# A change to a kernel

A Trainium2 kernel in raw Bass. Each change is traced through the code before it is run; then its result is given, and at the end why.

## The inputs

From the reference program:

~~~python
D_MODEL = 2048
BATCH = 1
SEQ = 512
DEPTH = 1
N_MIXERS = 3
HEAD_DIM = 64
N_HEADS = D_MODEL // HEAD_DIM
BRANCH = N_HEADS * HEAD_DIM
N_KV_A = N_HEADS // 8
KV_A = N_KV_A * HEAD_DIM
WINDOW = 128
BLOCK = 128
NORM_EPS = 1e-6
NEG = -1e30
A_COLS = BRANCH + 2 * KV_A + BRANCH
B_COLS = 4 * BRANCH
C_COLS = 4 * BRANCH + N_HEADS
DEPTH_2 = 2
MEM_TOKENS = 256
EPS = 1e-6
ROPE_THETA = 10000.0
Q_BLOCK = 128
MLA_HEADS = D_MODEL // 256
QK_NOPE_DIM = 128
QK_ROPE_DIM = 64
QK_HEAD_DIM = QK_NOPE_DIM + QK_ROPE_DIM
V_HEAD_DIM = 128
Q_LORA_RANK = D_MODEL // 4
KV_LORA_RANK = D_MODEL // 8
MLA_WIDTH = MLA_HEADS * V_HEAD_DIM
CONV_WIDTH = D_MODEL // 4
CONV_K = 3
MEM_HEADS = 4
MEM_HEAD_DIM = D_MODEL // 16
MEM_WIDTH = MEM_HEADS * MEM_HEAD_DIM
MIX_WIDTH = MLA_WIDTH + CONV_WIDTH + MEM_WIDTH
IN_SPLITS = (Q_LORA_RANK, KV_LORA_RANK, QK_ROPE_DIM, CONV_WIDTH, CONV_WIDTH, CONV_WIDTH, MEM_WIDTH, MIX_WIDTH)
_drawn_inputs = setup_inputs
def setup_inputs(seed=0):
    out = dict(first_inputs(seed))
    for name, value in second_inputs(seed + 1).items():
        if name != "x":
            out[name + "_2"] = value
    return out
def setup_inputs(seed=0):
    import zlib
    import numpy as np
    out = dict(_drawn_inputs(seed))
    spreads = {}
    factors = {'q_norm_g_2': 8.0, 'kv_norm_g_2': 8.0, 'mem_norm_g_2': 8.0, 'post_norm_g_2': 3.068}
    for name, (base, spread) in spreads.items():
        noise = np.random.default_rng([zlib.crc32(name.encode()), seed]).standard_normal(out[name].shape)
        drawn = base * np.exp(spread * noise) if base else spread * noise
        out[name] = __import__('jax').numpy.asarray(drawn.astype(out[name].dtype))
    for name, factor in factors.items():
        out[name] = (out[name] * factor).astype(out[name].dtype)
    return out
~~~

## The kernel

This version passes the check below. Parts that the changes do not touch are left out, as marked.

~~~python
def build(nc, xT, memT, mem, pos, gains, gain_row, sinks, consts, window, w1, w2, out):
    from contextlib import ExitStack
    import numpy as np
    import concourse.bass as bass
    from concourse import mybir
    F32, F32R, I32 = mybir.dt.float32, mybir.dt.float32r, mybir.dt.int32
    ACT = mybir.ActivationFunctionType
    ALU = mybir.AluOpType
    AX = mybir.AxisListType
    P = 128
    D, S, MEM = 2048, 512, 256
    KT, TB, MB = D // P, S // P, MEM // P
# ... lines 13 to 18 left out
    LAYERS, MLA, MH, CT = 2, 8, 4, 4
# ... lines 20 to 33 left out
    IDENT, ONES, SLOPE, FREQ, PHASE, SIGN, C_COLS = 0, 128, 256, 288, 289, 290, 291
# ... lines 35 to 46 left out
        memory = p // N2 + (p % N2 >= QL)
# ... lines 48 to 54 left out
    X_PARTS = (slice(0, 2), slice(2, 4), slice(4, 8), slice(8, 12), slice(12, 16))
    FIRST = (slice(0, 512), slice(512, 1024), slice(1024, 2048))
    POSTN, PREN, QN, KVN = 2, 3, 4, 5
    def norm_no(l, which):
        return l * 4 + which
    SQ_LAYER = KT + KT + QRT + KVRT
    QUADS, BLK = P // 32, 32
    SEEN = 2 * TB - 1
    T1 = QUADS * 2 * SEEN * BLK
    ODD = KT // 2
# ... lines 65 to 72 left out
    def sq_no(l, which):
        return l * SQ_LAYER + (0, KT, 2 * KT, 2 * KT + QRT, SQ_LAYER)[which - 2]
    def loads_of(l, w):
        slot = w % XR
        return slot, l * len(range(slot, ODD, XR)) + (w // XR + 1)
# ... lines 78 to 80 left out
        .rearrange("l p c -> p l c")
    ctx = ExitStack()
    with ctx:
        free = [(nc.sbuf_base + 63) // 64 * 64]
        def sb(name, cols, dt=F32, at=None):
            if at is None:
                at = free[0]
                free[0] += (cols * 4 + 63) // 64 * 64
            return nc.alloc_sbuf_tensor_at(name, [P, cols], dt, offset=at)
        raw = [sb(f"raw{s}", CW) for s in range(2)]
        hi = [sb(f"hi{s}", CW, F32R) for s in range(2)]
        lo = [sb(f"lo{s}", CW, F32R) for s in range(2)]
        h_hi, h_lo = sb("h_hi", KT * S, F32R), sb("h_lo", KT * S, F32R)
        g0 = free[0]
        g = sb("g", KT * S)
        m0 = free[0]
        m_hi, m_lo = sb("m_hi", KT * MEM, F32R), sb("m_lo", KT * MEM, F32R)
# ... lines 98 to 108 stand in the diff
        sqacc, sq = sb("sqacc", S), sb("sq", 2 * S)
# ... lines 110 to 116 stand in the diff
        win = sb("win", TB * 256, at=m1 + 12288)
        memrow1 = sb("memrow1", D, at=m1 + 2048)
        memrow0, sqx = sb("memrow0", D, at=a0 + 8192), sb("sqx", 4 * S, at=a0)
        kt = sb("kt", 2 * S, at=a0)
        x_rows, x_piece = sb("x_rows", TB * D, at=m0), [sb(f"x_piece{n}", 4 * S, at=a0 + 8192 * n) for n in range(2)]
        prob_m = sb("prob_m", TB * MEM, at=m0 + 12288)
        qn_lo, kn_lo = sb("qn_lo", S, F32R, at=m0 + 12288), sb("kn_lo", S, F32R, at=m0 + 14336)
        qn_hi, kn_hi = sb("qn_hi", S, F32R, at=m1), sb("kn_hi", S, F32R, at=m1 + 2048)
        pt2, pt2_low = sb("pt2", TB * S, at=m0 + 12288), sb("pt2_low", TB * S, F32R, at=m0 + 12288)
        l_lo = sb("l_lo", (QRT + KVRT) * S, F32R, at=m1 + 4096)
        kr_lo, rot = sb("kr_lo", S, F32R, at=a0), sb("rot", S, at=a0 + 2048)
        k_hi, k_lo = sb("k_hi", 640, F32R, at=a0), sb("k_lo", 640, F32R, at=a0 + 2560)
        vcur, q1 = sb("vcur", 512, at=a0 + 5120), sb("q1", 2 * S, F32R, at=a0 + 7168)
        k_lo_all = sb("k_lo_all", 2 * S, F32R, at=a0 + 11264)
        htmp, xr = sb("htmp", HT * S, at=m0 + 12288), sb("xr", 2 * XR * S, at=a0)
        u = sb("u", S + 2, at=a0 + 4096)
        qacc, rxx = sb("qacc", S, at=a0 + 4096), sb("rxx", S, at=m1)
        qm_hi, qm_lo = sb("qm_hi", S, F32R, at=m1), sb("qm_lo", S, F32R, at=m1 + 2048)
        mv, mk = sb("mv", MB * 512, at=a0 + 8192), sb("mk", MH * MEM, at=a0 + 12288)
        mv_lo, mk_lo = sb("mv_lo", MB * 512, F32R, at=a0 + 8192), sb("mk_lo", MH * MEM, F32R, at=a0 + 12288)
# ... lines 137 to 145 left out
        ident, ones = cst[:, IDENT:IDENT + P], cst[:, ONES:ONES + P]
        ms, r, nt, half = st[:, 0:4], st[:, 4:8], st[:, 8:12], st[:, 12:16]
        mx, nm, ls, es, rl = (st[:, 16 + 8 * i:24 + 8 * i] for i in range(5))
        ss, r_rows = st[:, 56:58], st[:, 58:62]
        ssq, tot = st[:, 80:96], st[:, 96:100]
        r_sq, r_scale, r_minus = (st[:, 64 + 4 * i:68 + 4 * i] for i in range(3))
        acc = [ctx.enter_context(nc.psum_tensor(f"acc{s}", [P, 512], F32)) for s in range(2)]
        ov = [ctx.enter_context(nc.psum_tensor(f"ov{s}", [P, 512], F32)) for s in range(2)]
        sc = ctx.enter_context(nc.psum_tensor("sc", [P, 2048], F32))
        def bank(b, n=512, off=0):
            return sc[:, 512 * b + off:512 * b + off + n]
        def tile(t, n=S):
            return slice(t * n, (t + 1) * n) if isinstance(t, int) else bass.ds(t * n, n)
        last_sums = [[bank(b) for b in range(TB)], (acc[0][:, :], ov[1][:, :], acc[1][:, :], ov[0][:, :])]
# ... lines 160 to 172 left out
        def sem(name):
            return ctx.enter_context(nc.semaphore(name))
# ... lines 175 to 187 left out
        x_squared, x_added = sem("x_squared"), sem("x_added")
        diag_done, r_done, norm_link, half_set = (sem(n) for n in ("diag_done", "r_done", "norm_link", "half_set"))
# ... lines 190 to 217 left out
        def _(sp):
# ... lines 219 to 223 left out
            def load_x(c):
                part = slice(X_PARTS[c].start * S, X_PARTS[c].stop * S)
                sp.dma_start(g[:, part], xT[:, part]).then_inc(x_in[c], 16)
# ... lines 227 to 239 left out
            sp.dma_start(cst[:, :], consts).then_inc(consts_in, 16)
# ... lines 241 to 320 left out
            for n in range(2 * TB):
                part = tile(n, D // 2)
                sp.wait_ge(row_ready, n + 1)
                sp.dma_start(out[:, part], g[:, part]).then_inc(out_stored, 16)
            sp.wait_ge(out_stored, 2 * TB * 16)
        @block.gpsimd
        def _(pool):
# ... lines 328 to 377 left out
            for l in range(LAYERS):
                pool.wait_ge(y_hi_done, l * KT + KT)
                settle()
                if l == 0:
                    pool.dma_start(posi[:, :], pos.partition_broadcast(P)).then_inc(pos_in, 16)
                pool.dma_start(area[:, :], memT).then_inc(memory_in, 16)
                add_squares(sqacc, sq_no(l, POSTN), KT)
                root(norm_no(l, POSTN))
                root(norm_no(l, PREN))
                add_squares(qacc, sq_no(l, QN), QRT)
                root(norm_no(l, QN))
                add_first_squares(qacc, sq_no(l, KVN))
                root(norm_no(l, KVN))
# ... lines 391 to 399 left out
            for b in range(TB):
                pool.wait_ge(ms_done, norm_no(LAYERS, POSTN) + b + 1)
                pool.tensor_tensor(r[:, b:b + 1], ms[:, b:b + 1], half[:, b:b + 1], ALU.pow).then_inc(rs_done, 1)
        @block.tensor
        def _(pe):
# ... lines 405 to 438 left out
            def features_first():
                c, d, lag = chunk1(0), chunk1(1), 4
                def wait_piece(ch, k):
                    for n, part in enumerate(FIRST[:2]):
                        if k * P == part.start:
# ... lines 444 to 486 left out
                ins.then_inc(chunk_done, 1)
            def rows_low_last(c, tiles, to, x_hi, x_lo, n, meanwhile):
                pe.wait_ge(hi_done, c.n + 1)
                cols = CW // tiles
                for low_ in range(2):
                    if low_:
                        pe.wait_ge(lo_done, c.n + 1)
                    for b in range(n // P):
                        for pause, other in meanwhile:
                            if (low_, b) == pause:
                                other()
                        for j in range(tiles):
                            w, x = tile(j, cols), slice(j * n + b * P, j * n + (b + 1) * P)
                            if low_:
                                ins = pe.matmul(to(b), x_hi[:, x], lo[c.slot][:, w], start=False, stop=False)
                            else:
# ... lines 503 to 521 stand in the diff
            rows(chunk1(3), KT // 2, KT // 2, lambda b: bank(b, 256), h_hi, h_lo, S, ((1, lambda: spread(0, ov[0][:, :])),))
            def scores_first(i):
                pe.wait_ge(q_split, i + 1)
                pe.wait_ge(kcur_done, i * 3 + 3)
                for b in range(TB):
                    for par in range(2):
                        to = bank(2 * par + b // 2, 256, b % 2 * 256)
                        q, k = tile(par * TB + b, P), slice(b * P, b * P + 256)
                        pe.matmul(to, q1[:, q], k_hi[:, k], start=True, stop=False)
                        ins = pe.matmul(to, q1[:, q], k_lo[:, k], start=False, stop=True)
                ins.then_inc(scores1, 1)
            def values_first(i):
                pe.wait_ge(pt1_in, i * (QUADS * 16) + QUADS * 16)
                pe.wait_ge(vcur_done, i * 2 + 2)
                pe.wait_ge(y1, i + 1)
                for kb in range(TB):
                    at, n = 2 * kb * BLK, (2 if kb < TB - 1 else 1) * BLK
                    for par, rows_ in enumerate(HALVES):
                        to = ov[par][rows_, kb * P:kb * P + QUADS * n].rearrange("p (b a i) -> p a b i", a=QUADS, i=BLK)
# ... lines 541 to 545 left out
            def pair(i, first):
                features(chunk1(PAIR1, i), h_hi, h_lo,
                         meanwhile=[(9, lambda: spread(1, ov[1][:, 0:MEM], MEM, zt))] if first else [])
# ... lines 549 to 591 left out
            for l in range(LAYERS):
                out_product(l)
                def memory_keys(c, to, pause=0, meanwhile=None):
                    ch = chunk2(l, MEMORY + KEYS[c])
                    pe.wait_ge(lo_done, ch.n + 1)
                    for k in range(KT):
                        if k == pause and meanwhile is not None:
                            meanwhile()
                        w, x = tile(k, P), tile(k, MEM)
                        ins = passes(to, hi[ch.slot][:, w], lo[ch.slot][:, w], m_hi[:, x], m_lo[:, x], k == 0, k == KT - 1)
                    ins.then_inc(chunk_done, 1)
                def memory_values(c):
                    ch = chunk2(l, MEMORY + VALUES[c])
                    first, last = VALUES[c] == min(VALUES), VALUES[c] == max(VALUES)
                    pe.wait_ge(lo_done, ch.n + 1)
                    for b in range(MB):
                        for j in range(MVT[c]):
                            k = sum(MVT[:c]) + j
                            w, x = tile(j), slice(k * MEM + b * P, k * MEM + (b + 1) * P)
                            ins = passes(bank(2 + b), hi[ch.slot][:, w], lo[ch.slot][:, w], m_hi[:, x], m_lo[:, x],
                                         first and j == 0, last and j == MVT[c] - 1, True)
                    ins.then_inc(chunk_done, 1)
# ... lines 614 to 620 stand in the diff
                memory_keys(2, bank(1, MEM))
                memory_values(4)
                memory_keys(3, bank(1, MEM, MEM))
                memory_values(0)
                features_behind_x(chunk2(l, QL), chunk2(l, QL + 1), l * KT)
                features_low_last(chunk2(l, QL + 2), h_hi, h_lo)
# ... lines 627 to 643 stand in the diff
                    pe.wait_ge(mkv_lo_done, l * 2 + 1)
                    for b in range(TB):
                        q, k = tile(b, P), tile(c, MEM)
                        ins = passes(bank(b, MEM), qm_hi[:, q], qm_lo[:, q], mk_hi[:, k], mk_lo[:, k], True, True)
                    ins.then_inc(scores_m, 1)
                def turn_mem(c):
                    pe.wait_ge(probs_m, l * MH + (c + 1))
                    for b in range(TB):
                        for k in range(MB):
                            ins = pe.transpose(bank(b, P, k * P), prob_m[:, b * MEM + k * P:b * MEM + (k + 1) * P], ident)
                    ins.then_inc(turned_m, 1)
                def values_mem(c):
                    pe.wait_ge(ptm_done, l * MH + (c + 1))
                    pe.wait_ge(om_done, l * MH + (c + 1))
                    pe.wait_ge(mkv_lo_done, l * 2 + 2)
                    for k in range(MB):
                        w = slice(k * 512 + c * P, k * 512 + (c + 1) * P)
                        ins = passes(ov[0][:, :], mv_hi[:, w], mv_lo[:, w], ptm_hi[:, tile(k)], ptm_lo[:, tile(k)],
# ... lines 662 to 672 left out
                def project(c, j):
# ... lines 674 to 676 left out
                    for k in range(KVRT):
                        ins = product(c, ov[1][:, :], UK[j] + k * P, tile(k), k == 0, k == KVRT - 1)
                    return ins
                def project_pair(c):
                    for k in range(QRT):
                        product(c, bank(0), k * QW[0] + P, tile(KVRT + k), k == 0, k == QRT - 1)
                    for b in range(TB):
                        for k in range(KVRT):
                            ins = product(c, bank(1 + b // 2, 2 * P, b % 2 * 2 * P), UV + k * 2 * P,
                                          slice(k * S + b * P, k * S + (b + 1) * P), k == 0, k == KVRT - 1, True)
                    return ins
                def scores_head(no, i, j):
                    pe.wait_ge(v_done, l * (MLA // 2) + (i + 1))
                    pe.wait_ge(qk_done, no)
                    for b in range(TB):
                        q = tile(b, P)
                        passes(bank(b), qn_hi[:, q], qn_lo[:, q], kn_hi[:, :], kn_lo[:, :], True, False)
                        pe.matmul(bank(b), qr[:, q], kr_hi[:, :], start=False, stop=False)
                        pe.matmul(bank(b), qr[:, q], kr_lo[:, :], start=False, stop=True).then_inc(scores2, 1)
                def values_head(no, i, j):
                    pe.wait_ge((v_first_lo, v_second_lo)[j], l * (MLA // 2) + (i + 1))
                    pe.wait_ge(y_a, no)
                    to = ov[0][:, :].rearrange("p (h b a i) -> p a h b i", h=2, b=2, a=QUADS)
                    for k in range(TB):
                        if k % 2 == 0:
                            pe.wait_ge(pt2_lo, (no - 1) * 2 + (k // 2 + 1))
                        high_, low_ = (x[:, :].rearrange("p (a h k b i) -> p k a h b i", a=QUADS, h=2, k=TB, b=2)[:, k] for x in (pt_hi, pt2_low))
                        ins = passes(to, v_hi[:, tile(k, P)], v_lo[j][:, tile(k, P)], high_, low_, k == 0, k == TB - 1)
# ... lines 705 to 784 left out
        def _(act):
            def split(c, width=CW):
# ... lines 787 to 789 left out
                act.activation(hi[c.slot][:, 0:width], raw[c.slot][:, 0:width], ACT.Copy).then_inc(hi_done, 1)
# ... lines 791 to 795 left out
            def y_hi_tile(t):
                act.activation(h_hi[:, tile(t)], g[:, tile(t)], ACT.Copy).then_inc(y_hi_done, 1)
            act.wait_ge(gains_in, 16)
            act.activation(r_rows[:, 0:1], gn[:, 0:1], ACT.Copy)
            def split_first(s, n):
                act.wait_ge((first_in[s] + loaded[s:s + 1])[n], 16)
                act.activation(hi[s][:, FIRST[n]], raw[s][:, FIRST[n]], ACT.Copy)\
                    .then_inc(hi_first[s] if n < 2 else hi_done, 1)
            def x_squares(*pairs):
                for w in pairs:
                    if w >= 2:
                        act.wait_ge(x_added, w - 1)
                    act.activation(sqx[:, tile(w % 2, 2 * S)], g[:, tile(w, 2 * S)], ACT.Square).then_inc(x_squared, 1)
            def x_hi(part):
                act.wait_ge(x_in[X_PARTS.index(part)], 16)
                for t in range(part.start, part.stop):
                    act.activation(h_hi[:, tile(t)], g[:, tile(t)], ACT.Copy, scale=gn[:, col(PRE1 + t)]).then_inc(h_hi_done, 1)
# ... lines 813 to 833 left out
            for c in range(2):
                act.wait_ge(evacuated[chunk1(c).slot], 2)
                for j in range(2):
                    for half_ in range(2):
                        ins = act.activation(k_hi_all[HALVES[half_], tile(2 * c + j)], kt[HALVES[j], tile(c)], ACT.Copy)
                ins.then_inc(k_hi_in, 1)
            multiplied(chunk1(3))
            for b in range(TB):
                ins = act.activation(vall[:, tile(b, 256)], bank(b, 256), ACT.Copy, scale=r_rows[:, b:b + 1])
            ins.then_inc(v_in, 1)
            def q_hi(i, qc):
                act.wait_ge(evacuated[qc.slot], qc.accs + 1)
                act.wait_ge(scores1, i + 1)
                for par, half_ in enumerate(HALVES):
                    ins = act.activation(q1[half_, tile(par)], qt[half_, :], ACT.Copy)
                ins.then_inc(q_hi_done, 1)
            def exps_first(i):
                for par in range(2):
                    act.wait_ge(shift1, i * 2 + (par + 1))
                    for n in range(par * TB, par * TB + TB):
                        act.activation(prob1[:, tile(n, 256)], prob1[:, tile(n, 256)], ACT.Exp,
                                       bias=nm[:, n:n + 1], accum_out=ls[:, n:n + 1])
                    act.activation(es[:, tile(par, TB)], es[:, tile(par, TB)], ACT.Exp).then_inc(exp1, 1)
            def tanh_first(i, zc, first=False):
                act.wait_ge(evacuated[zc.slot], zc.accs + 1)
                if not first:
                    act.wait_ge(sg_done, i)
                act.activation(tz, zt[:, :], ACT.Tanh, scale=0.5).then_inc(tanh1, 1)
            def pair(i, first):
                qc, zc = chunk1(PAIR1, i), chunk1(PAIR1 + 1, i)
                split(zc)
                q_hi(i, qc)
                split(chunk1(PAIR1 + 2, i))
                exps_first(i)
# ... lines 868 to 873 stand in the diff
            split(q_b)
            q_hi(A, q_a)
            split(z_a)
            exps_first(A)
            split(z_b)
            q_hi(B, q_b)
            exps_first(B)
            split(wo_first)
            tanh_first(A, z_a)
            def early_y_hi_tiles(gates):
                act.wait_ge(h_half_read, gates)
                for t in range(EARLY):
                    y_hi_tile(t)
            def y_hi_tiles(nxt, last_ready, weights_at=KT, weights=None):
                for t in range(EARLY, KT // 2):
                    y_hi_tile(t)
                split(nxt)
# ... lines 891 to 906 left out
            def output_tile(l, t, slot, c, nxt, width=CW):
# ... lines 908 to 910 left out
                square(acc[c.slot][:, :], t + sq_no(l, POSTN), slot)
                act.activation(g[:, tile(t)], acc[c.slot][:, :], ACT.Copy).then_inc(evacuated[c.slot], 1)
            def m_hi_pair(l, w):
                act.wait_ge(m_normed, l * KT + (w * 2 + 2))
                act.activation(m_hi[:, tile(w)], area[:, tile(w)], ACT.Copy).then_inc(m_hi_done, 1)
            def output(l):
# ... lines 917 to 923 left out
                m_hi_pair(l, ODD - 1)
# ... lines 925 to 929 left out
            for l in range(LAYERS):
                output(l)
                split(chunk2(l, MEMORY + 1), MW[1])
                act.wait_ge(m_done, l * ODD + ODD)
# ... lines 934 to 936 left out
                for t in range(KT):
# ... lines 938 to 943 left out
                    act.activation(h_hi[:, tile(t)], g[:, tile(t)], ACT.Copy, scale=gn[:, col(l * GN + (GL + PRE + t))])\
                        .then_inc(h_hi_done, 1)
                    if t % 2 == 1:
# ... lines 947 to 949 left out
                        if w + XR < ODD:
                            reload_residual(l, w + XR)
                    if t == FIRST_SQUARES[1] + 2:
                        for n in range(2):
                            square(g[:, tile(FIRST_SQUARES[n])], sq_no(l, PREN) + n, n)
                for w in STORE_LAST:
                    act.dma_start(residual[:, col(l + 1), tile(w, 2 * S)], g[:, tile(w, 2 * S)]).then_inc(stored, 16)
                def latent(p, t):
                    c = chunk2(l, p)
                    multiplied(c)
                    act.activation(g[:, tile(t)], acc[c.slot][:, :], ACT.Copy).then_inc(evacuated[c.slot], 1)
                def latent_square(t, which, j):
                    c = chunk2(l, QL + j) if which == QN else chunk2(l, KVL + j)
                    act.wait_ge(evacuated[c.slot], c.accs + 1)
                    square(g[:, tile(t)], sq_no(l, which) + j, j % 2)
                def memory_keys(half_, src):
                    act.activation(mk[:, tile(half_)], src, ACT.Copy).then_inc(mk_in, 1)
# ... lines 967 to 970 left out
                for n in range(2, KT):
                    square(g[:, tile(SQUARES[n])], sq_no(l, PREN) + n, n % 2)
                memory_keys(0, ov[1][:, :])
                memory_keys(1, bank(1))
                act.activation(mv[:, :], sc[:, 1024:2048], ACT.Copy)
                latent(QL + 2, MLA + KVRT + 2)
                split(chunk2(l, KVL))
                for j in range(3):
                    latent_square(MLA + KVRT + j, QN, j)
                latent(QL + 3, MLA + KVRT + 3)
                split(chunk2(l, KVL + 1))
                latent_square(MLA + KVRT + 3, QN, 3)
                act.wait_ge(stored, (l + 1) * 16 * len(STORE_LAST))
                act.wait_ge(r_done, norm_no(l, PREN) + 1)
                act.activation(r_h, bank(1), ACT.Copy).then_inc(r_x_in, 1)
                latent(KVL, MLA)
                latent_square(MLA, KVN, 0)
                split(chunk2(l, KPE))
                latent(KVL + 1, MLA + 1)
                latent_square(MLA + 1, KVN, 1)
                def latent_hi(t, slot, count):
                    act.wait_ge(lat_normed, count)
                    act.activation(m_hi[:, tile(t)], htmp[:, tile(slot)], ACT.Copy).then_inc(lat_hi_done, 1)
# ... lines 994 to 997 left out
                for n in range(2):
                    ins = act.activation(kr_hi[64 * n:64 * n + 64, :], rot[0:64, :], ACT.Copy)
# ... lines 1000 to 1007 left out
                def turned_mem(c):
                    act.wait_ge(turned_m, l * MH + (c + 1))
                    for b in range(TB):
                        act.activation(ptm_hi[:, :].rearrange("p (k q) -> p k q", k=MB)[:, :, tile(b, P)],
                                       bank(b, MEM).rearrange("p (k q) -> p k q", k=MB), ACT.Copy).then_inc(ptm_hi_done, 1)
                for raw_, hi_ in ((mk, mk_hi), (mv, mv_hi)):
                    act.activation(hi_[:, :], raw_[:, :], ACT.Copy).then_inc(mkv_hi_done, 1)
                for c in range(MH):
# ... lines 1016 to 1020 left out
                    act.activation(qm_hi[:, :], acc[ch.slot][:, :], ACT.Copy).then_inc(qm_hi_done, 1)
# ... lines 1022 to 1024 left out
                    for b in range(TB):
                        ins = act.activation(prob_m[:, tile(b, MEM)], bank(b, MEM), ACT.Exp, scale=r_scale[:, b:b + 1],
                                             bias=nm[:, b:b + 1], accum_out=ls[:, b:b + 1])
                    ins.then_inc(exp_m, 1)
                def pt_high(no):
                    act.wait_ge(pt2_in, no * (QUADS * 16))
                    for n in range(2):
                        act.activation(keys_half(pt_hi, n), keys_half(pt2, n), ACT.Copy).then_inc(pt2_hi, 1)
                def head(i, j, first=False, last=False):
                    no = l * MLA + (i * 2 + (j + 1))
                    hc, ga, gb = (chunk2(l, HEAD + 3 * j + n, i, 6) for n in range(3))
                    def rotated():
                        if j == 0:
                            act.wait_ge(rot_link, l * MLA + (i * 2 + 2))
                        act.activation(qr[HALVES[j], :], rot[HALVES[j], :], ACT.Copy).then_inc(qr_hi_done, 1)
# ... lines 1040 to 1048 left out
                    act.activation(kn_hi[:, :], ov[1][:, :], ACT.Copy)
                    act.activation(qn_hi[:, :], acc[hc.slot][:, :], ACT.Copy).then_inc(qk_hi_done, 1)
                    if j == 0:
# ... lines 1052 to 1054 left out
                        for to, n in ((v_hi, 0), (v_raw[0], 0), (v_raw[1], 1)):
                            ins = act.activation(to[:, :].rearrange("p (k d) -> p k d", k=TB), both[:, :, n, :], ACT.Copy)
                        ins.then_inc(v_done, 1)
                    else:
                        act.activation(v_hi[:, :], v_raw[1][:, :], ACT.Copy).then_inc(v_second_hi, 1)
# ... lines 1060 to 1064 left out
                    for b in range(TB):
                        act.wait_ge(shift2, (no - 1) * TB + (b + 1))
                        act.activation(prob2[:, tile(b)], bank(b), ACT.Exp, scale=MLA_SCALE,
# ... lines 1068 to 1101 left out
        def _(dve):
            def split(c, width=CW):
                dve.wait_ge(hi_done, c.n + 1)
                dve.tensor_tensor(lo[c.slot][:, 0:width], raw[c.slot][:, 0:width], hi[c.slot][:, 0:width].bitcast(F32),
                                  ALU.subtract).then_inc(lo_done, 1)
            class Links:
                def __init__(self, sem_, start):
                    self.sem, self.start, self.n = sem_, start, 0
                def then(self, ins):
                    self.n += 1
                    ins.then_inc(self.sem, 1)
                    dve.wait_ge(self.sem, self.start + self.n)
            def newton(no, link, n=TB):
                dve.wait_ge(rs_done, no + 1)
                link.then(dve.tensor_tensor(nt[:, 0:n], r[:, 0:n], r[:, 0:n], ALU.mult))
                link.then(dve.tensor_tensor(nt[:, 0:n], nt[:, 0:n], ms[:, 0:n], ALU.mult))
                link.then(dve.tensor_scalar(nt[:, 0:n], nt[:, 0:n], -0.5, 1.5, ALU.mult, ALU.add))
                link.then(dve.tensor_tensor(r[:, 0:n], r[:, 0:n], nt[:, 0:n], ALU.mult))
            def diagonal(n=TB, diag=dg):
# ... lines 1121 to 1130 stand in the diff
            def latent_norm(no, link, count, features_):
                dve.wait_ge(sums_done, count)
                link.then(dve.tensor_tensor(nt, ov[0][:, 0:TB], r_sq, ALU.mult))
# ... lines 1134 to 1142 stand in the diff
                dve.sem_inc(m, 1)
            dve.wait_ge(gains_in, 16)
            def split_first(s, n):
                if n < 2:
                    dve.wait_ge(hi_first[s], n + 1)
                else:
                    dve.wait_ge(hi_done, s + 1)
                part = FIRST[n]
                dve.tensor_tensor(lo[s][:, part], raw[s][:, part], hi[s][:, part].bitcast(F32),
                                  ALU.subtract).then_inc(lo_first[s] if n < 2 else lo_done, 1)
            def x_lo(part):
                for t in range(part.start, part.stop):
                    dve.wait_ge(h_hi_done, t + 1)
                    dve.scalar_tensor_tensor(h_lo[:, tile(t)], g[:, tile(t)], gn[:, col(PRE1 + t)], h_hi[:, tile(t)].bitcast(F32),
                                             ALU.mult, ALU.subtract).then_inc((h_even, h_odd)[t % 2], 1)
            def add_x_squares(pairs):
                for w in pairs:
                    dve.wait_ge(x_squared, w + 1)
                    if w > 1:
                        dve.wait_ge(x_added, w)
                    a = sqx[:, 0:2 * S] if w == 1 else sq[:, :]
                    dve.tensor_tensor(sq[:, :], a, sqx[:, tile(w % 2, 2 * S)], ALU.add).then_inc(x_added, 2 if w == 1 else 1)
# ... lines 1165 to 1178 left out
            dve.wait_ge(x_added, ODD)
            dve.tensor_tensor(sqacc[:, :], sq[:, 0:S], sq[:, S:2 * S], ALU.add).then_inc(x_added, 1)
            split(chunk1(3))
            dve.wait_ge(consts_in, 16)
            token_norm(0, Links(norm_link, 0), 1, D)
            dve.tensor_copy(r_rows, r)
            split(chunk1(PAIR1))
            dve.wait_ge(r_done, 1)
            dve.tensor_copy(r_x[:, :], ov[0][:, :]).then_inc(r_x_in, 1)
# ... lines 1188 to 1194 left out
            norm(1, Links(norm_link, 4), D, ss, MB, zt)
            for c in range(2):
                dve.wait_ge(k_hi_in, c + 1)
                for j, half_ in enumerate(HALVES):
                    ins = dve.tensor_tensor(k_lo_all[half_, tile(c)], kt[half_, tile(c)],
                                            k_hi_all[half_, tile(2 * c + j)].bitcast(F32), ALU.subtract)
                ins.then_inc(k_lo_in, 1)
            def softmax_front(i):
                dve.wait_ge(scores1, i + 2)
                for par in range(2):
                    link = Links(soft1_link, i * 12 + par * 3)
                    half_, part = tile(par, 1024), tile(par, TB)
                    sink = snk[:, col(i * 2 + par)]
                    link.then(dve.scalar_tensor_tensor(prob1[:, half_], win[:, :], cst[:, col(i * 2 + (SLOPE + par))], sc[:, half_],
                                                       ALU.mult, ALU.add))
                    link.then(dve.tensor_reduce(mx[:, part], prob1[:, half_].rearrange("p (n k) -> p n k", n=TB), AX.X, ALU.max))
                    link.then(dve.tensor_scalar(mx[:, part], mx[:, part], sink, None, ALU.max))
                    dve.tensor_scalar(es[:, part], mx[:, part], -1.0, sink, ALU.mult, ALU.add)
                    dve.tensor_scalar(nm[:, part], mx[:, part], -1.0, None, ALU.mult).then_inc(shift1, 1)
            def softmax_back(i):
                for par in range(2):
                    link = Links(soft1_link, i * 12 + (6 + par * 3))
                    part = tile(par, TB)
                    dve.wait_ge(exp1, i * 2 + (par + 1))
                    link.then(dve.tensor_tensor(ls[:, part], ls[:, part], es[:, part], ALU.add))
                    link.then(dve.reciprocal(rl[:, part], ls[:, part]))
# ... lines 1221 to 1228 left out
            def y_first(i):
                dve.wait_ge(values1, i + 2)
                dve.wait_ge(sg_done, i + 1)
                for par in range(2):
                    rows_ = slice(HD * par, HD * par + HD)
                    ins = dve.scalar_tensor_tensor(g[rows_, tile(i)], ov[par][rows_, :], 0.5, sg[rows_, :], ALU.mult, ALU.mult)
                ins.then_inc(y1, 1)
            def q(i, qc):
# ... lines 1237 to 1240 left out
                for par, half_ in enumerate(HALVES):
                    ins = dve.tensor_tensor(q1[HALVES[1 - par], tile(par)], qt[half_, :], q1[half_, tile(par)].bitcast(F32),
                                            ALU.subtract)
                ins.then_inc(q_split, 1)
            def gate_first(i, zc, meanwhile=None):
                dve.wait_ge(chunk_done, zc.n + 1)
                dve.tensor_tensor(zt[:, :], acc[zc.slot][:, :], r_x[:, :], ALU.mult).then_inc(evacuated[zc.slot], 1)
# ... lines 1248 to 1250 left out
                dve.scalar_tensor_tensor(sg, tz, 1.0, zt[:, :], ALU.add, ALU.mult).then_inc(sg_done, 1)
# ... lines 1252 to 1261 left out
            def y_lo_tile(t, count):
                dve.wait_ge(y_hi_done, count)
                dve.tensor_tensor(h_lo[:, tile(t)], g[:, tile(t)], h_hi[:, tile(t)].bitcast(F32),
                                  ALU.subtract).then_inc(y_done, 1)
# ... lines 1266 to 1298 left out
            def m_normed_pair(l, w):
                for n in range(2):
                    x = tile(w * 2 + n, MEM)
                    normed(area[:, x], area[:, x], gn[:, col(l * KT + (w * 2 + n) + MEMG)], r_mem[:, :]).then_inc(m_normed, 1)
            def m_lo_pair(l, w):
                dve.wait_ge(m_hi_done, l * ODD + (w + 1))
                dve.tensor_tensor(m_lo[:, tile(w)], area[:, tile(w)], m_hi[:, tile(w)].bitcast(F32),
                                  ALU.subtract).then_inc(m_done, 1)
            rope = Links(rope_link, 0)
            def angles():
                ang, kf, tmp = cs[:, :], zt[:, :], dg[:, :]
                dve.wait_ge(pos_in, 16)
                rope.then(dve.tensor_copy(ang, posi[:, :]))
                rope.then(dve.tensor_scalar(ang, ang, cst[:, FREQ:FREQ + 1], None, ALU.mult))
                rope.then(dve.tensor_scalar(turns[:, :], ang, 1 / TWO_PI, None, ALU.mult))
                rope.then(dve.tensor_copy(kf, turns[:, :]))
                for part in (TURN_A, TURN_B, TURN_C):
                    rope.then(dve.scalar_tensor_tensor(ang, kf, -part, ang, ALU.mult, ALU.add))
                rope.then(dve.tensor_scalar(ang, ang, cst[:, PHASE:PHASE + 1], None, ALU.add))
# ... lines 1318 to 1322 left out
            def output(l):
# ... lines 1324 to 1335 left out
                m_lo_pair(l, ODD - 2)
                m_lo_pair(l, ODD - 1)
                if l == 0:
                    dve.wait_ge(sin_done, 1)
                    rope.then(dve.tensor_scalar(cs[:, :], cs[:, :], cst[:, SIGN:SIGN + 1], None, ALU.mult))
                split(chunk2(l, MEMORY), MW[0])
            dve.wait_ge(r_mem_done, 1)
            def x_scaled(t, l):
                normed(g[:, tile(t)], g[:, tile(t)], gn[:, col(l * KT + (t + POST))], bank(0)).then_inc(scaled, 1)
            for l in range(LAYERS):
# ... lines 1346 to 1349 left out
                token_norm(norm_no(l, POSTN), norm_links(l, POSTN), l * 4 + 2, D)
                split(chunk2(l, MEMORY + 2), MW[2])
                dve.wait_ge(r_done, norm_no(l, POSTN) + 1)
# ... lines 1353 to 1357 left out
                def h_low(t):
                    dve.wait_ge(h_hi_done, l * KT + (KT + t + 1))
                    dve.scalar_tensor_tensor(h_lo[:, tile(t)], g[:, tile(t)], gn[:, col(l * GN + (GL + PRE + t))],
                                             h_hi[:, tile(t)].bitcast(F32), ALU.mult, ALU.subtract).then_inc(h_done, 1)
# ... lines 1362 to 1374 left out
                def add_square(n):
                    dve.wait_ge(squared, sq_no(l, PREN) + (n + 1))
                    dve.wait_ge(added, sq_no(l, PREN) + (n + 2))
                    dve.tensor_tensor(sqacc[:, :], sqacc[:, :], sq[:, tile(n % 2)], ALU.add).then_inc(added, 1)
                dve.wait_ge(squared, sq_no(l, PREN) + 2)
                dve.tensor_tensor(sqacc[:, :], sq[:, 0:S], sq[:, S:2 * S], ALU.add).then_inc(added, 2)
# ... lines 1381 to 1389 left out
                link = norm_links(l, PREN)
                token_norm(norm_no(l, PREN), link, l * 4 + 3, D)
# ... lines 1392 to 1396 left out
                def latents(first, tiles, gain, r_b, before):
                    for n in range(tiles):
# ... lines 1399 to 1404 left out
                        dve.tensor_tensor(l_lo[:, x], htmp[:, tile(n % 2)], m_hi[:, x].bitcast(F32),
                                          ALU.subtract).then_inc(lat_done, 1)
                latent_norm(norm_no(l, QN), norm_links(l, QN), l * 4 + 4, QRT * P)
                split(chunk2(l, KPE))
                split(chunk2(l, CONV))
                dve.wait_ge(r_done, norm_no(l, QN) + 1)
# ... lines 1411 to 1413 left out
                latents(KVRT, QRT, QG, bank(0), 0)
                kc = chunk2(l, KPE)
                link = Links(kr_link, l * 4)
# ... lines 1417 to 1424 left out
                for half_ in HALVES:
                    ins = dve.tensor_tensor(kr_lo[half_, :], rot[0:64, :], kr_hi[0:64, :].bitcast(F32), ALU.subtract)
                ins.then_inc(evacuated[kc.slot], 1)
                split(chunk2(l, CONV + 1))
                latent_norm(norm_no(l, KVN), norm_links(l, KVN), l * 4 + 5, KVRT * P)
# ... lines 1430 to 1434 left out
                with dve.Fori(0, CT // 2) as i:
                    for j in range(2):
                        gc, xi, gb = (chunk2(l, CONV + 3 * j + n, i, 6) for n in range(3))
                        link = Links(conv_link, l * (4 * CT) + (i * 8 + 4 * j))
# ... lines 1439 to 1455 left out
                dve.wait_ge(r_done, norm_no(l, KVN) + 1)
# ... lines 1457 to 1459 left out
                latents(0, KVRT, KVG, bank(1), QRT)
                banks = sc[:, :].rearrange("p (b n) -> p b n", b=TB)
                for n, (raw_, hi_, lo_) in enumerate(((mk, mk_hi, mk_lo), (mv, mv_hi, mv_lo))):
                    dve.wait_ge(mkv_hi_done, l * 2 + (n + 1))
                    dve.tensor_tensor(lo_[:, :], raw_[:, :], hi_[:, :].bitcast(F32), ALU.subtract).then_inc(mkv_lo_done, 1)
                def ptm_low(c):
                    for b in range(TB):
                        dve.wait_ge(ptm_hi_done, (l * MH + c) * TB + (b + 1))
                        to, hi_, src = (x.rearrange("p (k q) -> p k q", k=MB) for x in (ptm_lo[:, :], ptm_hi[:, :].bitcast(F32), bank(b, MEM)))
                        ins = dve.tensor_tensor(to[:, :, tile(b, P)], src, hi_[:, :, tile(b, P)], ALU.subtract)
                    ins.then_inc(ptm_done, 1)
                for c in range(MH):
                    no, ch = l * MH + (c + 1), chunk2(l, QM + c)
                    link = Links(soft_m_link, l * (2 * MH) + 2 * c)
                    def mem_out(c):
                        dve.wait_ge(values_m, l * MH + (c + 1))
                        dve.tensor_copy(g[:, tile(CT + c)], ov[0][:, :]).then_inc(om_done, 1)
# ... lines 1477 to 1480 left out
                    dve.tensor_tensor(qm_lo[:, :], acc[ch.slot][:, :], qm_hi[:, :].bitcast(F32), ALU.subtract)\
# ... lines 1482 to 1485 left out
                    link.then(dve.tensor_reduce(mx[:, 0:TB], banks[:, :, 0:MEM], AX.X, ALU.max))
# ... lines 1487 to 1491 left out
                    for b in range(TB):
                        ins = dve.tensor_scalar(prob_m[:, tile(b, MEM)], prob_m[:, tile(b, MEM)], rl[:, b:b + 1], None, ALU.mult)
                    ins.then_inc(probs_m, 1)
                def pt_low(no):
                    for n in range(2):
                        dve.wait_ge(pt2_hi, (no - 1) * 2 + (n + 1))
                        dve.tensor_tensor(keys_half(pt2_low, n), keys_half(pt2, n), keys_half(pt_hi, n).bitcast(F32), ALU.subtract)\
                            .then_inc(pt2_lo, 1)
                def y_head(no, t):
                    dve.wait_ge(values2, no + 1)
                    dve.scalar_tensor_tensor(g[:, tile(t)], ov[0][:, :], 0.5, sg, ALU.mult, ALU.mult).then_inc(y_a, 1)
# ... lines 1503 to 1510 left out
                def head(i, j, first=False, last=False):
# ... lines 1512 to 1514 left out
                    link = Links(soft2_link, (no - 1) * (3 * TB))
# ... lines 1516 to 1520 left out
                    if j == 0:
                        if not first:
                            dve.wait_ge(y_b, l * MLA + i * 2)
                        rotate_pair(bank(0), Links(rot_link, l * MLA + i * 2))
# ... lines 1525 to 1527 left out
                    dve.tensor_tensor(kn_lo[:, :], ov[1][:, :], kn_hi[:, :].bitcast(F32), ALU.subtract)
                    dve.tensor_tensor(qn_lo[:, :], acc[hc.slot][:, :], qn_hi[:, :].bitcast(F32), ALU.subtract)\
                        .then_inc(evacuated[hc.slot], 1)
                    dve.wait_ge(qr_hi_done, no)
                    dve.tensor_tensor(qr[HALVES[1 - j], :], rot[HALVES[j], :], qr[HALVES[j], :].bitcast(F32), ALU.subtract)\
                        .then_inc(qk_done, 1)
                    if j == 0:
                        dve.wait_ge(v_done, l * (MLA // 2) + (i + 1))
                        dve.tensor_tensor(v_lo[0][:, :], v_raw[0][:, :], v_hi[:, :].bitcast(F32), ALU.subtract)\
                            .then_inc(v_first_lo, 1)
                    else:
                        dve.wait_ge(v_second_hi, l * (MLA // 2) + (i + 1))
                        dve.tensor_tensor(v_lo[1][:, :], v_raw[1][:, :], v_hi[:, :].bitcast(F32), ALU.subtract)\
# ... lines 1541 to 1549 left out
                    def shift(b):
                        one = slice(b, b + 1)
                        dve.wait_ge(scores2, (no - 1) * TB + (b + 1))
                        link.then(dve.tensor_reduce(mx[:, one], bank(b), AX.X, ALU.max))
                        dve.tensor_scalar(nm[:, one], mx[:, one], -MLA_SCALE, None, ALU.mult).then_inc(shift2, 1)
                    def scale(b):
                        one, pr = slice(b, b + 1), prob2[:, tile(b)]
                        dve.wait_ge(exp2, (no - 1) * TB + (b + 1))
                        link.then(dve.reciprocal(rl[:, one], ls[:, one]))
                        link.then(dve.tensor_scalar(pr, pr, rl[:, one], None, ALU.mult))
# ... lines 1560 to 1608 left out
            def scale_rows(cg, b):
                dve.wait_ge(row_squared, cg * TB + b + 1)
                part = row_part(b, cg)
                dve.tensor_tensor(g[:, part], last_at(cg, b), post_row[cg][:, :], ALU.mult).then_inc(row_scaled, 1)
# ... lines 1613 to 1623 left out
            link = Links(row_link, 0)
            for b in range(TB):
                no, one = norm_no(LAYERS, POSTN) + b, slice(b, b + 1)
                dve.wait_ge(row_squared, (CG - 1) * TB + b + 1)
                link.then(dve.tensor_reduce(tot[:, one], ssq[:, b * CG:(b + 1) * CG], AX.X, ALU.add))
                dve.tensor_scalar(ms[:, one], tot[:, one], 1.0 / D, EPS, ALU.mult, ALU.add).then_inc(ms_done, 1)
                scale_rows(CG - 1, b)
                dve.wait_ge(rs_done, no + 1)
                link.then(dve.scalar_tensor_tensor(nt[:, one], r[:, one], r[:, one], ms[:, one], ALU.mult, ALU.mult))
                link.then(dve.tensor_scalar(nt[:, one], nt[:, one], -0.5, 1.5, ALU.mult, ALU.add))
                link.then(dve.tensor_tensor(r[:, one], r[:, one], nt[:, one], ALU.mult))
                dve.wait_ge(row_scaled, (CG - 1) * TB + b + 1)
                for n in range(2):
                    part = tile(2 * b + n, D // 2)
                    dve.scalar_tensor_tensor(g[:, part], g[:, part], r[:, one], x_rows[:, part], ALU.mult, ALU.add)\
                        .then_inc(row_ready, 1)
def kernel(**inputs):
# ... lines 1641 to 1644 left out
    P, D, S, MEM, KT = 128, 2048, 512, 256, 16
# ... lines 1646 to 1670 left out
        mv, at = a["w_mv_2"][l].reshape(KT, P, 512).transpose(1, 0, 2), 0
# ... lines 1672 to 1675 left out
        memory = [values[1], keys[0], values[2], keys[1], values[3], keys[2], values[4], keys[3], values[0]]
# ... lines 1677 to 1704 left out
    consts = np.concatenate([
        np.eye(P, dtype=np.float32), np.ones((P, P), np.float32), np.broadcast_to(slopes, (P, 32)),
# ... lines 1707 to 1728 left out
~~~

## The check

Each version is built for the chip and then run in the instruction-level simulator with its race detector on. The run must end, and the outputs must be finite and agree with the reference within bounds. A version can fail by a data race, a semaphore race, a deadlock, NaN or inf, wrong values, a read of memory that it has not written, or a refusal by the build. The simulator fills memory that was never written with NaN and refuses most reads of bytes that still belong to an earlier tile. The race detector takes semaphore waits and drains, with what follows from them, as order. Queue order serves between TensorE's matmuls and transposes, except in the row-tile case below; on another engine it does not order a compute instruction's write after an earlier compute instruction's read, whatever the distance. It also counts as data races, when nothing orders them, two engines on one PSUM bank and 32-partition quadrant, reads included; two matmuls from different row tiles of one tiling mode into one bank and quadrant; and two Pool instructions in which different Q7 cores both read or both write the same 16 partitions, the cores being counted from each operand's start partition. A wait on an engine's compute instruction covers its earlier compute instructions. Most reads of SBUF or PSUM bytes last written under another tensor's name are refused, padding included.

## Change 1, to the kernel above

~~~diff
--- before.py
+++ after.py
@@ -98,11 +98,13 @@
         m1 = m0 + 4 * KT * MEM
         a0 = free[0]
         area = sb("area", 4096)
-        cst = sb("cst", C_COLS)
+        c0 = free[0]
+        cst, ones_r = sb("cst", C_COLS), sb("ones_r", P, F32R, at=c0 + 4 * ONES)
         gn = sb("gn", GL + LAYERS * GN)
         snk = sb("snk", 2 * PAIRS)
         cs = sb("cs", S)
-        zt, posi = sb("zt", S, at=free[0]), sb("posi", S, I32, at=free[0])
+        zt0 = free[0]
+        zt, posi = sb("zt", S, at=zt0), sb("posi", S, I32, at=zt0)
         kr_hi = sb("kr_hi", S, F32R)
         r_mem = sb("r_mem", MEM)
         qr = sb("qr", S, F32R, at=free[0])
@@ -110,7 +112,9 @@
         turns = sb("turns", S, I32, at=free[0])
         dg = sb("dg", S)
         r_x, qt, r_h = sqacc, dg, g[:, (KT - 1) * S:KT * S]
-        st = sb("st", 104)
+        s0 = free[0]
+        st, r_hi = sb("st", 104), sb("r_hi", TB, F32R)
+        dg_hi, dg_kv_lo, dg_lo = sb("dg_hi", S, F32R, at=s0 - 4 * S), sb("dg_kv_lo", S, F32R, at=m1 + 2048), sb("dg_lo", S, F32R, at=zt0)
         post_row = (cs, zt, dg, sqacc)
         prob1, pt1 = sb("prob1", 2048, at=m0), sb("pt1", 2048, at=m0 + 8192)
         k_hi_all, vall = sb("k_hi_all", KVH * S, F32R, at=m1), sb("vall", TB * 256, at=m1 + 8192)
@@ -503,19 +507,23 @@
                                 pe.matmul(to(b), x_hi[:, x], hi[c.slot][:, w], start=j == 0, stop=False)
                                 pe.matmul(to(b), x_lo[:, x], hi[c.slot][:, w], start=False, stop=False)
                 ins.then_inc(chunk_done, 1)
-            def sums(count_on, squares, of=sqacc):
+            def sums(count_on, squares, of=sqacc, one=ones_r[:, 0:1].bitcast(F32)):
                 pe.wait_ge(count_on, squares)
                 for b in range(TB):
-                    ins = pe.matmul(ov[0][:, b:b + 1], of[:, tile(b, P)], ones[:, 0:1], start=True, stop=True)
+                    ins = pe.matmul(ov[0][:, b:b + 1], of[:, tile(b, P)], one, start=True, stop=True)
                 ins.then_inc(sums_done, 1)
             def spread(no, to, n=S, diag=dg):
                 pe.wait_ge(diag_done, no + 1)
                 pe.matmul(to, ones, diag[:, 0:n], start=True, stop=True).then_inc(r_done, 1)
             for s in pe_from_one:
                 pe.sem_inc(s, 1)
+            def spread_parts(no, to, low_=dg_lo):
+                pe.wait_ge(diag_done, no + 1)
+                pe.matmul(to, ones_r[:, :], dg_hi[:, :], start=True, stop=False)
+                pe.matmul(to, ones_r[:, :], low_[:, :], start=False, stop=True).then_inc(r_done, 1)
             def first_sums():
                 pe.wait_ge(consts_in, 16)
-                sums(x_added, ODD + 1)
+                sums(x_added, ODD + 1, one=ones[:, 0:1])
             features_first()
             rows_low_last(chunk1(2), KT // 2, lambda b: bank(b, 256), h_hi, h_lo, S,
                           (((1, 1), first_sums),))
@@ -614,7 +622,7 @@
                 pe.wait_ge(m_done, l * ODD + ODD)
                 memory_values(1)
                 sums(added, sq_no(l, PREN) + 2)
-                memory_keys(0, ov[1][:, 0:MEM], 12, lambda: spread(norm_no(l, POSTN), bank(0)))
+                memory_keys(0, ov[1][:, 0:MEM], 12, lambda: spread_parts(norm_no(l, POSTN), bank(0)))
                 memory_values(2)
                 memory_keys(1, ov[1][:, MEM:2 * MEM])
                 memory_values(3)
@@ -627,17 +635,17 @@
                 features(chunk2(l, QL + 3), h_hi, h_lo, meanwhile=[(12, lambda: sums(added, sq_no(l, QN) + 2))])
                 def spread_prenorm():
                     pe.wait_ge(mk_in, l * 2 + 2)
-                    spread(norm_no(l, PREN), bank(1))
+                    spread_parts(norm_no(l, PREN), bank(1))
                 features(chunk2(l, KVL), h_hi, h_lo, meanwhile=[(8, spread_prenorm)])
                 sums(added, sq_no(l, KVN) + 2, qacc)
                 features(chunk2(l, KVL + 1), h_hi, h_lo)
-                spread(norm_no(l, QN), bank(0))
+                spread_parts(norm_no(l, QN), bank(0))
                 features(chunk2(l, KPE), h_hi, h_lo)
                 sums(added, sq_no(l, KVN) + (KVRT + 2), qacc)
                 with pe.Fori(0, CT // 2) as i:
                     for j in range(6):
                         features(chunk2(l, CONV + j, i, 6), h_hi, h_lo)
-                spread(norm_no(l, KVN), bank(1))
+                spread_parts(norm_no(l, KVN), bank(1), dg_kv_lo)
                 def scores_mem(c):
                     ch = chunk2(l, QM + c)
                     pe.wait_ge(evacuated[ch.slot], ch.accs + 1)
@@ -868,6 +876,7 @@
                 tanh_first(i, zc, first)
             pair(0, True)
             act.wait_ge(r_done, 2)
+            act.activation(ones_r[:, :], ones, ACT.Copy)
             act.activation(r_mem[:, :], ov[1][:, 0:MEM], ACT.Copy).then_inc(r_mem_done, 1)
             with act.Fori(1, A) as i:
                 pair(i, False)
@@ -1121,10 +1130,20 @@
                 for b in range(n):
                     ins = dve.tensor_scalar(diag[:, tile(b, P)], ident, r[:, b:b + 1], None, ALU.mult)
                 ins.then_inc(diag_done, 1)
+            def diagonals(link, low_=dg_lo):
+                link.then(dve.tensor_copy(r_hi[:, :], r))
+                link.then(dve.tensor_tensor(nt, r, r_hi[:, :].bitcast(F32), ALU.subtract))
+                for diag, part in ((dg_hi, r_hi[:, :].bitcast(F32)), (low_, nt)):
+                    for b in range(TB):
+                        ins = dve.tensor_scalar(diag[:, tile(b, P)], ident, part[:, b:b + 1], None, ALU.mult)
+                ins.then_inc(diag_done, 1)
             def norm(no, link, features_, sums_, n=TB, diag=dg):
                 dve.tensor_scalar(ms[:, 0:n], sums_, 1.0 / features_, EPS, ALU.mult, ALU.add).then_inc(ms_done, 1)
                 newton(no, link, n)
-                diagonal(n, diag)
+                if no < 2:
+                    diagonal(n, diag)
+                else:
+                    diagonals(link)
             def token_norm(no, link, count, features_):
                 dve.wait_ge(sums_done, count)
                 norm(no, link, features_, ov[0][:, 0:TB])
@@ -1134,9 +1153,9 @@
                 dve.tensor_scalar(ms, nt, 1.0 / features_, EPS, ALU.mult, ALU.add).then_inc(ms_done, 1)
                 newton(no, link)
                 link.then(dve.tensor_tensor(r, r, r_rows, ALU.mult))
-                diagonal()
+                diagonals(link, dg_lo if no % 4 == QN % 4 else dg_kv_lo)
             def norm_links(l, which):
-                return Links(norm_link, l * 21 + (8, 12, 17, 23, 29)[which - 2])
+                return Links(norm_link, l * 29 + (8, 14, 21, 29)[which - 2])
             def normed(to, src, gain, r_b):
                 return dve.scalar_tensor_tensor(to, src, gain, r_b, ALU.mult, ALU.mult)
             for m in dve_from_one:
~~~

### Trace

1. The diff, hunk by hunk.
   - Allocation A: `ones_r` (F32R, 128 columns) is laid over `cst` at `c0 + 4 * ONES`. `zt0` names the address of `zt`/`posi`.
   - Allocation B: `r_hi` (4 columns) is new. `dg_hi` is at `s0 - 2048`, `dg_kv_lo` at `m1 + 2048`, `dg_lo` at `zt0`.
   - PE: `sums` takes `one`, by default `ones_r` bitcast. `spread_parts` issues two F32R matmuls. `first_sums` keeps `ones`.
   - PE calls: POSTN, PREN, QN and KVN use `spread_parts`, KVN with `dg_kv_lo`.
   - ACT: a copy `ones` to `ones_r` after `r_done` 2.
   - DVE: `diagonals` adds two links. `norm` and `latent_norm` call it, and the `norm_links` starts change.

2. Addresses. `zt` and `posi` use `at=`, so `free[0]` does not move, and `kr_hi` is then allocated at the same address. So `zt`, `posi`, `kr_hi` and `dg_lo` share 2048 bytes. `dg` is 2048 bytes, a multiple of 64, directly before `st`, so `s0 - 4 * S` is exactly the start of `dg`. `ONES` is 128, so `ones_r` covers bytes 512..1023 of `cst`, columns 128..255. `SLOPE` at 256 and `ident` at 0..127 stay outside it. Net growth is 64 bytes for `r_hi`.

3. Is `ones` read under the name `cst` after ACT rewrites it? The printed readers are `first_sums` and `spread(0)`, `spread(1)`. `spread(1)` runs in PE's first pair and raises `r_done` to 2. ACT does `act.wait_ge(r_done, 2)` before the copy, which covers PE's earlier reads. The copy reads and writes the same bytes element for element, in one instruction. PE waited `consts_in` before that `r_done`, so the DMA is ordered too. Some PE code is left out; no printed line reads `ones` later.

4. Is `ones_r` written before PE reads it? Its first reader is a layer `sums`, with `sums_done` target `l*4+2`. That stands behind the whole pair loop, whose chunks wait, through DVE's splits, on `hi_done` from ACT splits issued after the copy. A wait on a later ACT instruction covers the copy. The bitcast read keeps the name `ones_r`.

5. Link counts. Norms 0 and 1 keep `diagonal`: 4 links each, ending at 8. Old: POSTN 8 to 12, PREN 12 to 17 (4 plus one hidden use of `link`), QN 17 to 23 (1+4+1), KVN 23 to 29, period 21. New: POSTN 8+6=14; PREN 14+6+1=21; QN 21+8=29; KVN 29+8=37. Layer 1 starts at 29+8=37, and its KVN runs 58 to 66. The tuple lost a fifth entry, which equalled the old next-layer start; every printed `which` is 2..5. All starts agree with the running count.

6. Which low buffer goes with which norm? `norm_no` gives POSTN 2/6, PREN 3/7, QN 4/8, KVN 5/9. In `latent_norm`, `no % 4 == 0` holds for 4 and 8, giving `dg_lo`; 5 and 9 give `dg_kv_lo`. PE passes `dg_kv_lo` only for KVN. Both sides match.

7. DVE hazards inside `diagonals`. `tensor_copy(r_hi, r)` is linked and waited, then `nt = r - r_hi` likewise. The eight `tensor_scalar` instructions therefore read settled scalars. `diag_done` is on the last, and a wait on it covers the earlier seven. The Trainium skill says VectorE's DRAIN does not make a same-engine read-after-write safe; these links supply the semaphore waits that it asks for.

8. The last four instructions now read `nt` without a link. Can a later write of `nt` race with them?
   - POSTN to PREN: DVE waits `r_done, norm_no(l, POSTN) + 1`, which PE raises only after `diag_done`.
   - PREN to QN: `latent_norm` writes `nt` at once after `sums_done`. The seventh PREN link comes after `token_norm`, and its wait covers the earlier DVE instructions.
   - QN to KVN, and KVN onwards: the `r_done` waits for QN and KVN stand between.
   The same waits cover `r_hi`. Closed.

9. `dg_lo` against `kr_hi`. In layer 0, QN writes `dg_lo`; PE reads it in `spread_parts(QN)` before `features(KPE)`. ACT fills `kr_hi` from `rot`, which DVE forms from the KPE product, later in PE order. During KVN, `kr_hi` is live, and the low part goes elsewhere. In layer 1, POSTN writes `dg_lo` after `sums_done` 6, which PE raises after all `scores_head` reads of `kr_hi`.

10. `dg_lo` against `zt`/`posi`. `angles` uses `posi` and `zt` through waited rope links; the `SIGN` multiply in `output(0)` follows `sin_done`, before POSTN's norm. The gate readers of `zt` are older. In the tail `post_row[1]` reuses `zt`, after the later `kr_hi` lifetime.

11. `dg_lo` and `dg_hi` across PREN and QN. PE runs the QN `sums` after the PREN spread, so DVE, which waits for them, does not write QN's diagonal early. `dg_hi` has the bytes of the old `dg`, and `dg_lo` is written and read at the same two points, so any order covering one covers the other. The PREN spread increments `r_done` on its second matmul, after both reads.

12. `dg_kv_lo` at `m1 + 2048 .. m1 + 4096`. It must live from KVN's norm through the conv loop until the spread. Neighbours: `rxx` ends at `m1 + 2048`; `l_lo` starts at `m1 + 4096`; `m_hi` latents end at `m0 + 12288`; `htmp` is used at `n % 2`, ending at `m0 + 16384 = m1`. `qm_lo` has the same bytes, but DVE writes it after `wait_ge(r_done, norm_no(l, KVN) + 1)`. `kn_hi` is later still. `m_lo`'s last PE readers, `memory_keys` and `memory_values`, precede the KVN `sums_done`. `HT` is left out; the printed accesses use two slots.

13. Matmul legality and banks. Both F32R operands are written as F32R by ACT or DVE. The output is 512 fp32, one bank. `start=True` then `start=False` accumulates high and low; the Trainium skill's PSUM page says the first clears only its own bank and quadrants, so the open `ov[1]` group around the POSTN spread is untouched. The destinations are those used before. In value, `r_hi + nt` recovers `r`, and only the low part is rounded again, an error near fp32 level.

14. Weighing. The riskiest new access is `dg_kv_lo`, held through the conv loop beside `rxx` and under `qm_lo`; the `r_done` wait for KVN closes its reuse, and the offsets keep it off its neighbours. The unlinked `nt` reads close by the PREN link and the `r_done` waits. The link starts add up. What remains open is only in unseen lines, so the forecast is that the version passes.

Verdict before the run: it passes the check (chance of passing: 84 in 100).

### Result

The version passed the check. It also gave the right result on a Trainium2 chip.

## Why change 1 passed

A near version read memory that it had not written, or went out of bounds:

~~~text
RuntimeError: Attempt to read data for sbuf tensor kr_hi_68 (id: 25) accessed memory that's potentially conflicting with
  - dg_lo_78 (line 89, 
~~~

From that version to this one:

~~~diff
--- before.py
+++ after.py
@@ -115,5 +115,5 @@
         s0 = free[0]
         st, r_hi = sb("st", 104), sb("r_hi", TB, F32R)
-        dg_hi, dg_lo = sb("dg_hi", S, F32R, at=s0 - 4 * S), sb("dg_lo", S, F32R, at=zt0)
+        dg_hi, dg_kv_lo, dg_lo = sb("dg_hi", S, F32R, at=s0 - 4 * S), sb("dg_kv_lo", S, F32R, at=m1 + 2048), sb("dg_lo", S, F32R, at=zt0)
         post_row = (cs, zt, dg, sqacc)
         prob1, pt1 = sb("prob1", 2048, at=m0), sb("pt1", 2048, at=m0 + 8192)
@@ -518,8 +518,8 @@
             for s in pe_from_one:
                 pe.sem_inc(s, 1)
-            def spread_parts(no, to):
+            def spread_parts(no, to, low_=dg_lo):
                 pe.wait_ge(diag_done, no + 1)
                 pe.matmul(to, ones_r[:, :], dg_hi[:, :], start=True, stop=False)
-                pe.matmul(to, ones_r[:, :], dg_lo[:, :], start=False, stop=True).then_inc(r_done, 1)
+                pe.matmul(to, ones_r[:, :], low_[:, :], start=False, stop=True).then_inc(r_done, 1)
             def first_sums():
                 pe.wait_ge(consts_in, 16)
@@ -646,5 +646,5 @@
                     for j in range(6):
                         features(chunk2(l, CONV + j, i, 6), h_hi, h_lo)
-                spread_parts(norm_no(l, KVN), bank(1))
+                spread_parts(norm_no(l, KVN), bank(1), dg_kv_lo)
                 def scores_mem(c):
                     ch = chunk2(l, QM + c)
@@ -1131,8 +1131,8 @@
                     ins = dve.tensor_scalar(diag[:, tile(b, P)], ident, r[:, b:b + 1], None, ALU.mult)
                 ins.then_inc(diag_done, 1)
-            def diagonals(link):
+            def diagonals(link, low_=dg_lo):
                 link.then(dve.tensor_copy(r_hi[:, :], r))
                 link.then(dve.tensor_tensor(nt, r, r_hi[:, :].bitcast(F32), ALU.subtract))
-                for diag, part in ((dg_hi, r_hi[:, :].bitcast(F32)), (dg_lo, nt)):
+                for diag, part in ((dg_hi, r_hi[:, :].bitcast(F32)), (low_, nt)):
                     for b in range(TB):
                         ins = dve.tensor_scalar(diag[:, tile(b, P)], ident, part[:, b:b + 1], None, ALU.mult)
@@ -1154,5 +1154,5 @@
                 newton(no, link)
                 link.then(dve.tensor_tensor(r, r, r_rows, ALU.mult))
-                diagonals(link)
+                diagonals(link, dg_lo if no % 4 == QN % 4 else dg_kv_lo)
             def norm_links(l, which):
                 return Links(norm_link, l * 29 + (8, 14, 21, 29)[which - 2])
~~~

The tightest place is the buffer for the low half of the KVN diagonal. `zt` and `posi` are placed with `at=zt0`, so `free[0]` does not move and `kr_hi` gets the same 2048 bytes. `dg_lo` at `zt0` therefore lies exactly on `kr_hi`.

For POSTN, PREN and QN this is harmless: in each layer ACT fills `kr_hi` only after the KPE product, which PE issues after the QN spread, and layer 0's `scores_head` reads come before layer 1's POSTN sums in PE order. At KVN `kr_hi` is filled, and `scores_head` still has to read it.

The near version called `diagonals(link)` there with no second choice and wrote `dg_lo` over `kr_hi`. Its message names both: a read of `kr_hi` meets bytes of `dg_lo`. The reader is likely `scores_head`, since DVE's own read for `kr_lo` comes before the KVN norm.

This version picks the buffer with `diagonals(link, dg_lo if no % 4 == QN % 4 else dg_kv_lo)`, and PE passes `dg_kv_lo` to the KVN spread. The new place, `m1 + 2048` to `m1 + 4096`, lies between `rxx` and `l_lo`. `m_lo`'s PE reads precede the KVN sums, and `qm_lo` is written after DVE's wait on `r_done` for KVN.

The deciding rule, that most reads of bytes last written under another name are refused, comes from the check and the message; the overlap comes from the code.

The trace in hindsight. The forecast was right. Step 9 decided it, with steps 6 and 12: `kr_hi` is live during KVN, the low half goes to `dg_kv_lo` on both engines, and that region is free. The link starts recount to 8, 14, 21, 29 and a period of 29, with layer 1's KVN from 58 to 66.

Steps 5 and 8 took the seventh PREN link from the old count, since its line is not printed. Step 12 used two slots of `htmp` because `HT` is not shown. The pass settles these for the simulator; the correct chip result agrees but proves no order.

To carry over. When a scratch buffer is laid over another tensor and a helper used at several points writes it, check the other tensor's lifetime at each call, and check that writer and reader pick the same buffer.
